# A change to a kernel

A Trainium2 kernel in Tile. Each change is traced through the code before it is run; then its result is given, and at the end why.

## The inputs

From the reference program:

~~~python
D_MODEL = 1024
BATCH = 1
SEQ = 4096
DEPTH = 1
DEC_BATCH = 8
DEC_SEQ = 8
PAST_LEN = 16384
PAGE_SIZE = 128
HEAD_DIM = 64
D_RWKV = D_MODEL // 2
D_ATTN = D_MODEL - D_RWKV
N_RWKV_HEADS = D_RWKV // HEAD_DIM
N_Q_HEADS = D_ATTN // HEAD_DIM
N_KV_HEADS = 2
Q_PER_KV = N_Q_HEADS // N_KV_HEADS
WINDOW = 128
D_DECAY_LORA = 64
D_AAA_LORA = 64
D_PLE = 256
D_SHIFT = 3 * D_RWKV + D_DECAY_LORA + D_AAA_LORA
D_KV = N_KV_HEADS * HEAD_DIM
D_IN = D_SHIFT + D_RWKV + D_ATTN + 2 * D_KV + D_ATTN
NORM_EPS = 1e-6
LNX_EPS = 64e-5
NEG_INF = -1e30
kernel_name = 'hymba_rwkv7_swa_sink_step'
_first_inputs = setup_inputs
_narrow_inputs = setup_inputs
~~~

The reference program's inputs, by name, type and shape:

~~~text
x_prompt: float32 [1, 4096, 1024]
x_sample: float32 [8, 8, 1024]
state_rwkv: float32 [1, 8, 8, 64, 64]
state_shift: float32 [1, 8, 1, 1664]
cache_k: float32 [1, 8, 128, 2, 64]
cache_v: float32 [1, 8, 128, 2, 64]
p_prompt: float32 [1, 1, 4096, 256]
p_sample: float32 [1, 8, 8, 256]
g_norm: float32 [1, 1024]
w_in: float32 [1, 1024, 3456]
mu_shift: float32 [1, 1664]
w0: float32 [1, 512]
w_dec2: float32 [1, 64, 512]
a0: float32 [1, 512]
w_a2: float32 [1, 64, 512]
k_k: float32 [1, 512]
k_a: float32 [1, 512]
r_k: float32 [1, 8, 64]
lnx_w: float32 [1, 512]
lnx_b: float32 [1, 512]
q_norm_w: float32 [1, 64]
k_norm_w: float32 [1, 64]
sinks: float32 [1, 8]
w_out: float32 [1, 1024, 1024]
g_ple: float32 [1, 1024]
w_ple_gate: float32 [1, 1024, 1024]
w_ple_proj: float32 [1, 256, 1024]
~~~

## The kernel

This version passes the check below. Parts that the changes do not touch are left out, as marked.

~~~python
import heapq
from contextlib import ExitStack
import numpy as np
import concourse.bass as bass
import concourse.tile as tile
from concourse import mybir
from concourse.masks import make_identity
from concourse._compat import with_exitstack
F32 = mybir.dt.float32
F32R = mybir.dt.float32r
F16 = mybir.dt.float16
BF16 = mybir.dt.bfloat16
I32 = mybir.dt.int32
U32 = mybir.dt.uint32
# ... lines 15 to 24 left out
GN = 2
AB = 5
SUP = 256
# ... lines 28 to 31 left out
RSQRT_MAGIC = 1597463007.0
V_MU = 0
V_W0 = 13
V_A0 = 17
V_KK = 21
V_KA = 25
V_RK = 29
V_GN = 33
V_GP = 41
# ... lines 41 to 54 stand in the diff
def shape_constants():
    r = np.arange(128)[:, None] % 64
    c = np.arange(64)[None, :]
    f = lambda m: np.broadcast_to(m, (128, m.shape[1])).astype(np.float32)
    cm = np.zeros((128, M_ALL), np.float32)
    def put(col, m):
        cm[:, col:col + m.shape[1]] = f(m)
# ... lines 62 to 70 stand in the diff
    for i, b in enumerate((1, 2, 4, 8, 16, 32)):
        put(M_LEV + 64 * i, f((r // (2 * b) == c // (2 * b)) & (r // b != c // b) & (c < r)) - eye)
    t = np.arange(SUP)[None, :]
    put(M_RST, f(t % CH != 0))
    put(M_RSTS, f(c % 8 != 0))
    put(M_IND, (np.arange(128)[:, None] // 64 == np.arange(2)[None, :]))
    put(M_BROW, f(r // 8 == np.arange(8)[None, :]))
    q = np.arange(128)[:, None]
# ... lines 79 to 81 left out
class Pools:
    def __init__(self, by_tag, other):
        self.by_tag, self.other = by_tag, other
    def tile(self, shape, dt, tag, **kw):
        return self.by_tag.get(tag, self.other).tile(shape, dt, tag=tag, **kw)
# ... lines 87 to 107 left out
def hybrid_step(ctx: ExitStack, tc: tile.TileContext, I, O):
    nc = tc.nc
    T = I["x"].shape[0]
    NSUP = T // SUP
    NT = T // 128
    vec, act, pool, pe, sync = nc.vector, nc.scalar, nc.gpsimd, nc.tensor, nc.sync
    cst = ctx.enter_context(tc.tile_pool(name="cst", bufs=1))
    drp = ctx.enter_context(tc.tile_pool(name="drp", bufs=1, space=DRAM))
    def bc(ap, n):
        return ap.rearrange("p (a o) -> p a o", o=1).to_broadcast([ap.shape[0], ap.shape[1], n])
    def bcm(ap, n):
        return ap.rearrange("p (o a) -> p o a", o=1).to_broadcast([ap.shape[0], n, ap.shape[1]])
# ... lines 120 to 122 left out
    with tc.high_priority(offset=3000):
        sync.dma_start(vecs, I["vecs"])
    def vcol(c):
        return vecs[:, c:c + 1]
    wsl = ctx.enter_context(tc.tile_pool(name="wsl", bufs=1))
# ... lines 128 to 131 left out
    y_d = [drp.tile([SUP, 512], F32, name=f"y_d{j}") for j in range(NSUP)]
    y_d.append(drp.tile([NS, 512], F32, name="y_ds"))
    q_d = [drp.tile([128, NQ], F32, name=f"q_d{i}") for i in range(NT)]
    q_d.append(drp.tile([NS, NQ], F32, name="q_ds"))
    z_d = [drp.tile([128, DM], F32, name=f"z_d{i}") for i in range(NT)]
    z_d.append(drp.tile([NS, DM], F32, name="z_ds"))
    def together(calls, after=()):
        for i, (out, lhs, rhs) in enumerate(calls):
            ins = pe.matmul(out, lhs, rhs, start=True, stop=True)
            follow(ins, i, after)
    def alternate(a, b):
        return [x for pair in zip(a, b) for x in pair]
    def follow(ins, i, after=()):
# ... lines 145 to 150 left out
    def rsqrt_steps(tmp, x, y, scale, floor_, eps, who=""):
        p, n = x.shape[0], x.shape[1]
        xx = tmp.tile([128, 10], F32, tag="rs_x" + who, name="rs_x", bufs=2)[:p, :n]
        xh = tmp.tile([128, 10], F32, tag="rs_h" + who, name="rs_h", bufs=2)[:p, :n]
        t = tmp.tile([128, 10], F32, tag="rs_t" + who, name="rs_t", bufs=2)[:p, :n]
        a = tmp.tile([128, 10], F32, tag="rs_a" + who, name="rs_a", bufs=2)[:p, :n]
# ... lines 157 to 161 left out
        pool.tensor_scalar(xh, xx, -0.5, 0.0, ALU.mult, ALU.add)
        for it in range(3):
            pool.tensor_tensor(t, a, a, ALU.mult)
            pool.tensor_tensor(t, t, xh, ALU.mult)
            pool.tensor_scalar(t, t, 1.0, 1.5, ALU.mult, ALU.add)
            pool.tensor_tensor(y if it == 2 else a, t, a, ALU.mult)
    def rsqrt_column(tmp, x, y, scale, eps):
        p = x.shape[0]
# ... lines 170 to 176 left out
    def col_max(tmp, ps, mx, out):
        m = tmp.tile([128, 1], F32, tag="cm_m", name="cm_m", bufs=1)
        vec.tensor_reduce(m, mx, AX.X, ALU.max, apply_absolute_value=True)
        vec.tensor_scalar(m, m, 1e-30, None, ALU.max)
        ex = tmp.tile([128, 256], F32, tag="nex", name="cm_x", bufs=1)[:, 0:128]
# ... lines 182 to 184 left out
    def weight_scale(tmp, psum, mx, g, ng, col, post):
        if g is not None:
            m3 = mx.rearrange("p (g k) -> p g k", k=KT)
            vec.tensor_tensor(m3, m3, bcm(g, ng), ALU.mult)
        top = tmp.tile([128, 1], F32, tag="sw_t", name="sw_t", bufs=1)
# ... lines 190 to 192 left out
        gs = tmp.tile([128, KT], F32, tag="sw_g", name="sw_g", bufs=2)
# ... lines 194 to 200 left out
    def split(st, gs, hi, lo):
        act.activation(hi, st, AF.Copy, scale=gs)
        vec.scalar_tensor_tensor(lo, st, gs, hi, ALU.mult, ALU.subtract)
    def resident_weights(tmp, psum, W, src, groups, gcol, temp, cols, post):
        parts, S = {}, []
        for i, (a, b) in enumerate(groups):
# ... lines 207 to 210 left out
            def peak(k, d):
                if k == 0:
                    d["mx"] = tmp.tile([128, KT], F32, tag="sw_r", name="sw_r", bufs=4)
# ... lines 214 to 216 left out
            def convert(k, d, i=i, a=a, b=b):
                st, gs = d[k], d["gs"][:, k:k + 1]
                v = W[k][:, a:b].bitcast(F16)
# ... lines 220 to 226 left out
    def streamed_weights(tmp, psum, src, c0, groups, gcol, col, post, after=None):
# ... lines 228 to 237 left out
        def peak(k, g):
            if not d:
                d["mx"] = tmp.tile([128, 2 * KT], F32, tag="sw_m", name="sw_m", bufs=1)
# ... lines 241 to 249 left out
        def convert(k, g):
            a, b = groups[g]
            st = fetch(k, g)
            w = wsl.tile([128, 512], F32, tag="parts", name="parts", bufs=2).bitcast(F16)[:, 0:2 * (b - a)].rearrange(
# ... lines 254 to 256 left out
            if k % 2 == 0:
                wd[k // 2, g] = drp.tile([128, 2, 2, b - a], F16, name=f"wd{col}_{k}{g}")
# ... lines 259 to 263 left out
    def read_weights(wd, kk, g):
        n = wd[kk, g].shape[-1]
        w = ring().rearrange("p k n -> p (k n)").bitcast(F16)[:, 0:4 * n].rearrange("p (k i n) -> p k i n", k=2, i=2)
# ... lines 267 to 270 left out
    def embed_scales(tmp, psum):
        srcs = [(0, I["pT"], k, a, min(a + 512, T)) for k in range(2) for a in range(0, T, 512)]
        srcs += [(0, I["psT"], k, 0, NS) for k in range(2)]
        srcs += [(1, I["w_proj"], k, a, a + 512) for k in range(2) for a in (0, 512)]
        d, L = {}, []
        first = [min(i for i, x in enumerate(srcs) if x[0] == w) for w in range(2)] + [len(srcs)]
        def peak(i, w, src, k, a, b):
            if not d:
                d["mx"] = tmp.tile([128, 2 * KT + 8], F32, tag="sw_p", name="sw_p", bufs=1)
# ... lines 280 to 282 left out
        def scale():
            top = tmp.tile([128, 2], F32, tag="sw_q", name="sw_q", bufs=1)
# ... lines 285 to 290 left out
        for i, x in enumerate(srcs):
# ... lines 292 to 294 left out
    def phase1():
        with ExitStack() as es:
            sp = [es.enter_context(tc.tile_pool(name=f"p1{n}", bufs=2)) for n in "bcde"]
            ck = es.enter_context(tc.tile_pool(name="p1k", bufs=1))
            pg = es.enter_context(tc.tile_pool(name="p1g", bufs=1, space=PSUM))
            pw = es.enter_context(tc.tile_pool(name="p1w", bufs=1, space=PSUM))
            pm = es.enter_context(tc.tile_pool(name="p1m", bufs=2, space=PSUM))
            pi = es.enter_context(tc.tile_pool(name="p1i", bufs=2, space=PSUM))
            pc = es.enter_context(tc.tile_pool(name="p1h", bufs=1, space=PSUM))
            py = es.enter_context(tc.tile_pool(name="p1y", bufs=1, space=PSUM))
            cm = ck.tile([128, M_END], F32, name="cm")
            sync.dma_start(cm, I["masks"][:, 0:M_END])
# ... lines 307 to 322 stand in the diff
            def more_mbd():
                t = [wsl.tile([128, 512], F32, tag="prep", name="mbd", bufs=2).bitcast(F16).rearrange(
                    "p (m t) -> p m t", t=128) for i in range(2)]
# ... lines 326 to 333 stand in the diff
            vec.tensor_scalar(dv[:, 17:21], vecs[:, V_A0:V_A0 + 4], 0.5, None, ALU.mult)
            vec.tensor_scalar(dv[:, 21:25], vecs[:, V_KA:V_KA + 4], 0.5, None, ALU.mult)
# ... lines 336 to 348 stand in the diff
            sync.dma_start(lnb, I["lnx_b"])
            shin = ck.tile([128, NFB, 8], F32, name="shin")
            sync.dma_start(shin, I["shift"])
            carry = ck.tile([128, NFB], F32, name="carry")
            pool.memset(carry, 0.0)
# ... lines 354 to 360 stand in the diff
            for a in range(M_END, M_ALL, 512):
                b = min(a + 512, M_ALL)
# ... lines 363 to 368 stand in the diff
                if i > 1 and k < KT - 1:
                    return None
                if i == 0:
                    tag, bufs = ("AR", AB) if k < AB else ("UV", 3)
                else:
                    tag, bufs = ("TM", "LA")[k // 4] if i == 1 else "Ar", 4
                return sb.tile([128, 512], F32, tag=tag, name="wt", bufs=bufs)
            steps1, W1 = resident_weights(sb, mps, WS, I["w_in"], G1, V_GN, temp1, D1, 1.0 / XS)
            steps2, wdq = streamed_weights(sb, mps, I["w_in"], DSH, G2, V_GN, 2, 1.0 / XS)
            steps3, wdz = streamed_weights(sb, mps, I["w_in"], DSH + NQ, G3, V_GN, 4, 1.0 / XS)
            steps4, wdo = streamed_weights(sb, mps, I["w_out"], 0, G3, None, 6, 0.5, LAST)
            steps5, wdg = streamed_weights(sb, mps, I["w_gate"], 0, G3, V_GP, 8, 1.0 / XS, LAST)
# ... lines 381 to 387 left out
            def group_tile(u, key, shape, bufs):
                g = GD.setdefault(u // GN, {})
                if key not in g:
                    g[key] = sb.tile(shape, F32, tag=key, name=key, bufs=bufs)
# ... lines 392 to 398 left out
            NEXT = dict(zip(ORDER, ORDER[1:]))
# ... lines 400 to 402 left out
            SD = {}
            READM = []
            def info(j):
                smp = j == NSUP
                return smp, (NS if smp else SUP), (1 if smp else 4)
            def x_tok(j, h):
                smp, n, nch = info(j)
                n = NS if smp else 128
                if j == ORDER[0]:
                    xt = sb.tile([128, 256], F32, tag="krv"[h % 3], name="xtok", bufs=3)[:n]
                else:
                    xt = sb.tile([128, 256], F32, tag="xtok", name="xtok", bufs=XT)[:n]
                r0 = 0 if smp else j * SUP + 128 * (h // 4)
                sync.dma_start(xt, I["xs" if smp else "x"][r0:r0 + n, 256 * (h % 4):256 * (h % 4) + 256])
                SD.setdefault(j, {})["x", h] = xt
            def x_feat(j, k):
                smp, n, nch = info(j)
                xf = sb.tile([128, 2, SUP], F32, tag="xf", name="xf", bufs=2)[:, :, :n]
                src = I["xsT"] if smp else I["xT"][:, j * SUP:(j + 1) * SUP]
                sync.dma_start(xf, src[128 * k:128 * k + 256].rearrange("(k p) t -> p k t", p=128))
                SD.setdefault(j, {})["xf", k] = xf
            def x_stats(j):
                L = []
                smp, n, nch = info(j)
                d = SD.setdefault(j, {})
                np_ = NS if smp else 128
                nh = 1 if smp else 2
                ss2 = sb.tile([128, 2, 4], F32, tag="ss2", name="ss2")[:np_, :nh]
                ss = sb.tile([128, 2], F32, tag="ss", name="ss")[:np_, :nh]
                def sq(h):
                    act.activation(d["x", h], d["x", h], AF.Square, accum_out=ss2[:, h // 4, h % 4:h % 4 + 1])
# ... lines 434 to 437 left out
                rs = sb.tile([128, 2], F32, tag="rs", name="rs")[:np_, :nh]
                def rstd():
                    vec.tensor_reduce(ss, ss2, AX.X, ALU.add)
                    rsqrt_steps(sb, ss, rs, 1.0 / DM, None, 1e-6)
                L.append((3.0, rstd))
                def spread():
                    ps = pg.tile([128, SUP], F32, tag="g", name="rb_ps")
                    for h in range(nh):
                        ex = sb.tile([128, 128], F32, tag="rex", name="rex", bufs=1)
                        vec.tensor_copy(ex[:np_], rs[:, h:h + 1].to_broadcast([np_, 128]))
                        pe.transpose(ps[:, h * 128:h * 128 + np_], ex[:np_], ident[:np_, :np_])
                    rb = sb.tile([128, SUP], F32, tag="rb", name="rb", bufs=1)[:, :n]
                    act.activation(rb, ps[:, :n], AF.Copy, scale=XS)
                    d["rb"] = rb
                L.append((1.0, spread))
                return L
            def x_split(j, k):
                smp, n, nch = info(j)
                d = SD[j]
                xf, rb = d["xf", k], d["rb"]
                t, bufs = ("s", 4) if smp else ("", XB)
                xh = sb.tile([128, 2, n], F16, tag="xh" + t, name="xh", bufs=bufs)
                xl = sb.tile([128, 2, n], F16, tag="xl" + t, name="xl", bufs=bufs)
                vec.tensor_tensor(xf, xf, bcm(rb, 2), ALU.mult)
                act.activation(xh, xf, AF.Copy)
                vec.tensor_tensor(xl, xf, xh, ALU.subtract)
                for i in range(2):
                    d["xh", k + i], d["xl", k + i] = xh[:, i], xl[:, i]
                if k + 4 < KT:
                    x_feat(j, k + 4)
            def gemm(j, blk, fin):
                smp, n, nch = info(j)
                st = {}
                def part(k):
                    if k == 0:
                        st["ps"] = pg.tile([128, SUP], F32, tag="g", name="g_ps")[:, :n]
                    xh, xl = SD[j]["xh", k], SD[j]["xl", k]
                    pos = 0 if blk == 12 else 3 * (blk % 4) + (2, 1, 3)[blk // 4]
                    grp = max(pos - 1, 0) // 3
                    wh, wl = W1[k, grp]
                    c = 128 * pos - G1[grp][0]
                    cs = slice(c, c + 128)
                    ps = st["ps"]
                    pe.matmul(ps, wh[:, cs], xh, start=k == 0, stop=False)
                    pe.matmul(ps, wh[:, cs], xl, start=False, stop=False)
                    LAST["g"] = pe.matmul(ps, wl[:, cs], xh, start=False, stop=k == KT - 1)
# ... lines 484 to 489 left out
            def shift(j, blk, ps, out):
                smp, n, nch = info(j)
# ... lines 492 to 494 left out
                act.activation(out, ps, AF.Copy, scale=om)
                if smp:
                    pv = ps.rearrange("p (b t) -> p b t", t=8)
                    ov = out.rearrange("p (b t) -> p b t", t=8)
                    vec.scalar_tensor_tensor(ov[:, :, 1:8], pv[:, :, 0:7], mud, ov[:, :, 1:8], ALU.mult, ALU.add)
                    vec.scalar_tensor_tensor(ov[:, :, 0], shin[:, blk, :], mu, ov[:, :, 0], ALU.mult, ALU.add)
                    act.activation(shin[:, blk, :], pv[:, :, 7], AF.Copy, scale=d1)
                else:
                    vec.scalar_tensor_tensor(out[:, 1:n], ps[:, 0:n - 1], mud, out[:, 1:n], ALU.mult, ALU.add)
                    vec.scalar_tensor_tensor(out[:, 0:1], carry[:, blk:blk + 1], mu, out[:, 0:1], ALU.mult, ALU.add)
                    act.activation(carry[:, blk:blk + 1], ps[:, n - 1:n], AF.Copy, scale=d1)
# ... lines 506 to 519 stand in the diff
                        shift(j, blk, ps, t)
# ... lines 521 to 534 stand in the diff
                    READM.append(act.activation(ta, ps2, AF.Tanh, scale=0.5, bias=dcol(17 + p)))
                    d["L"], d["ta"] = th, ta
                    pool.tensor_scalar(th, th, -0.5 * EXP_M_HALF, -0.5 * EXP_M_HALF, ALU.mult, ALU.add)
                L = gemm(j, 12, lora)
                for p in range(4):
                    L += gemm(j, 4 + p, fin(p, "k", 4 + p))
                    L.append((0.0, lambda p=p: dec(p)))
                    L += gemm(j, p, fin(p, "r", p))
                    last = gemm(j, 8 + p, fin(p, "v", 8 + p))
                    L += last
                return L
            def stage_w(j):
                halves = [(j, 0), (j, 1)] + ([(NSUP, 0)] if j == ORDER[0] else [])
                L = []
                def part(k, i, g, st):
                    jj, h = halves[i]
                    d, m = SD[jj], NS if jj == NSUP else 128
                    if k == 0:
                        st["ps"] = pw.tile([128, 512], F32, tag="w", name="w_ps")[:m, :st["n"]]
                    if i == 0 and k % 2 == 0:
                        st["w", k // 2] = read_weights(wdq if g < 2 else wdz, k // 2, g % 2)
                    xh, xl = d["xh", k][:, 128 * h:128 * h + m], d["xl", k][:, 128 * h:128 * h + m]
# ... lines 557 to 559 left out
                    for x, i in ((xh, 0), (xl, 0), (xh, 1)):
                        for a in range(0, st["n"], c):
                            pe.matmul(st["ps"][:, a:a + c], x, w[:, k % 2, i, a:a + c], start=k == 0 and x is xh and i == 0 and a == 0, stop=k == KT - 1 and i == 1 and a + c == st["n"])
                def fin(i, g, st):
# ... lines 564 to 566 left out
                    if g < 2:
                        act.activation(z, st["ps"], AF.Copy, scale=dsc[:m, 2:3])
                    else:
                        act.activation(z, st["ps"], AF.Tanh, scale=dsc[:m, 5:6])
                        vec.scalar_tensor_tensor(z, z, 1.0, st["ps"], ALU.add, ALU.mult)
                    act.dma_start((q_d if g < 2 else z_d)[i][:, a:b], z)
                for g, (a, b) in enumerate(G2 + G3):
                    st = {"n": b - a}
                    for i, (jj, h) in enumerate(halves):
# ... lines 576 to 585 left out
            def stage_c(u):
                j, p = units[u]
                smp, n, nch = info(j)
                d = UD[u]
                nb = 8 if smp else 4
                sg = n // nb
                hw = NS if smp else 128
                nh = 1 if smp else 2
# ... lines 594 to 596 left out
                def s1():
                    sq = sb.tile([128, SUP], F32, tag="fc", name="sq", bufs=2)[:, :n]
# ... lines 599 to 601 left out
                    vec.tensor_tensor_scan(lw, rsts if smp else rst, lw, 0.0, ALU.mult, ALU.add)
# ... lines 603 to 612 left out
                def s3():
# ... lines 614 to 622 left out
                    f = sb.tile([128, SUP], F32, tag="fc", name="fac", bufs=2)[:, :n]
# ... lines 624 to 627 left out
                def s3a():
                    d["k2"] = sb.tile([128, SUP], F32, tag="k2", name="k2", bufs=1)[:, :n]
                L.append((0.0, s3a))
                L.append((1.0, s3))
                def s4():
                    AR = sb.tile([128, 4, 2, CH], F32, tag="AR", name="AR", bufs=AB)
                    BK = sb.tile([128, 4, 2, CH], F32, tag="BK", name="BK", bufs=3)
                    d["AR"], d["BK"] = AR, BK
                    if smp:
# ... lines 637 to 643 left out
                    for q in range(2):
                        qs = slice(64 * q, 64 * q + 64)
                        d["w_ab"].append(pool.tensor_tensor(bk[1 - q][qs], c_seg(d["k2"])[qs], c_seg(d["L"])[qs], ALU.mult))
                    vec.scalar_tensor_tensor(d["r"], d["r"], vcol(V_RK + p), d["k2"], ALU.mult, ALU.mult)
                L.append((1.0, s4))
                def s5():
                    ex = sb.tile([128, 256], F32, tag="nex", name="nex", bufs=1).rearrange(
# ... lines 651 to 653 left out
                    ps = pm.tile([128, SUP], F32, tag="m", name="nb_ps")
# ... lines 655 to 659 left out
                def s6():
                    vec.tensor_tensor(d["ta"], d["ta"], d["k"], ALU.mult)
                    d["w_ab"].append(vec.tensor_tensor(d["art"], c_seg(d["k"]), d["P"][:, :, 0:sg], ALU.mult))
                    for q in range(2):
                        qs = slice(64 * q, 64 * q + 64)
                        d["w_ab"].append(vec.tensor_tensor(d["bk"][q][qs], c_seg(d["ta"])[qs], c_seg(d["L"])[qs], ALU.mult))
                L.append((1.0, s6))
                def s8():
# ... lines 668 to 670 left out
                    bo = group_tile(u, "bo", [128, GN, nch], 3)
                    for q in range(2):
                        os_ = slice(64 - 64 * q, 128 - 64 * q)
                        for h in range(min(nch, 2)):
                            last = act.activation(bo[os_, h::2], pb[64 * h:64 * h + 64, :nh, q], AF.Copy)
# ... lines 676 to 678 left out
                def s9():
# ... lines 680 to 684 left out
                    if smp:
                        d["s0"] = (UV.rearrange("p c q f -> p (c q f)")[:, 128:512].rearrange("p (b v) -> p b v", v=64),
                                   d["AR"][:, 1])
                        src = I["srwkv"][p].rearrange("p (b v) -> p b v", v=64)
                        sync.dma_start(d["s0"][0], src[:, 0:6])
                        sync.dma_start(d["s0"][1], src[:, 6:8])
                    for q in range(2):
                        os_ = slice(64 - 64 * q, 128 - 64 * q)
                        for r in range(min(nch, 2)):
                            last = act.activation(UV[os_, r:nch:2, q, :],
                                                  ps[64 * r:64 * r + 64, :nh, 64 * q:64 * q + 64], AF.Copy)
# ... lines 696 to 698 left out
            HALF = [slice(0, 64), slice(64, 128)]
            READ = []
            def stage_d(g):
                us = [g * GN + i for i in range(GN)]
                j = units[us[0]][0]
                smp, n, nch = info(j)
                ds = [UD[u] for u in us]
                d = GD[g]
                nb = GN * nch
                L = []
                def a0():
                    for e in ds:
                        e["LA"] = sb.tile([128, 2, 4, 64], F32, tag="LA", name="LA", bufs=4)
                        e["Ar"] = sb.tile([128, 2, 4, 64], F32, tag="Ar", name="Ar", bufs=4)
                    d["Nf"] = nf[1 if smp else 0]
                L.append((0.0, a0))
                def with_states(e):
                    ps = pi.tile([128, 8, 2, 8], F32, tag="i", name="x_ps")
                    AR = e["AR"]
                    for b in range(8):
                        sv = e["s0"][0][:, b] if b < 6 else e["s0"][1][:, b - 6]
                        for qs in HALF:
                            pe.matmul(ps[qs, b], sv[qs], AR[qs, 0, :, 8 * b:8 * b + 8], start=True, stop=True)
                    READ.append(act.activation(AR[:, 2].rearrange("p i (b t) -> p b i t", t=8), ps, AF.Copy))
                if smp:
                    for e in ds:
                        L.append((0.5, lambda e=e: with_states(e)))
                def tmat(i):
                    e = ds[i]
                    pss = [pm.tile([128, 4, 128], F32, tag="m", name="t_ps") for q in range(2)]
# ... lines 729 to 742 stand in the diff
                            act.activation(e["LA"][qs, q], e["AR"][qs, :, 0, :], AF.Copy)
                for i in range(GN):
                    L.append((1.76, lambda i=i: tmat(i)))
                def m0():
                    Nf = d["Nf"][:, :nb]
                    if j == LATER and len(mbd) == 1:
                        more_mbd()
                    M = d["M"] = [x[:, :nb] for x in mbd[g % len(mbd)]]
                    for q, hs in enumerate(HALF):
                        own = slice(64 * q, 64 * q + 64)
                        act.activation(M[0][hs, :, own], Nf[hs], AF.Copy)
                        vec.tensor_tensor(M[1][hs, :, own], Nf[hs], M[0][hs, :, own], ALU.subtract)
                    if len(mbd) > 1:
                        DG = wsl.tile([128, 512], F32, tag="parts", name="DG", bufs=2).bitcast(F16).rearrange(
                            "p (a m t) -> p a m t", a=2, t=64)
                    else:
                        DG = sb.tile([128, 2, GN * 4, 64], F16, tag="DG", name="DG", bufs=2)[:, :, :nb]
                    vec.tensor_tensor(DG[:, 1], Nf, bcm(mg1, nb), ALU.mult)
                    d["DG"] = DG
                L.append((1.2, m0))
                def tmt(e):
                    ps = pm.tile([128, 4, 128], F32, tag="m", name="bk_ps")
                    for c in range(nch):
                        pe.transpose(ps[:, c, :], e["BK"][:, c].rearrange("p a t -> p (a t)"), ident)
                    e["TM"] = sb.tile([128, 4, 2, 64], F32, tag="TM", name="TM", bufs=4)
                    READM.append(act.activation(e["TM"][:, :nch].rearrange("p c q f -> p c (q f)"), ps[:, :nch], AF.Copy))
                for e in ds:
                    L.append((0.45, lambda e=e: tmt(e)))
                def mm(ps, lhs, rhs, fixed=False):
                    return [(ps[hs, m, :], lhs[hs, m, :], rhs[hs] if fixed else rhs[hs, m, :])
                            for m in range(nb) for hs in HALF]
                def mmd(ps, part, rhs):
                    together([(ps[:, m, :], d["M"][part][:, m], rhs(m)) for m in range(nb)])
                def mm2(ps, lhs1, lhs2, rhs, after):
                    i = 0
                    for m in range(nb):
                        for lhs, first in ((lhs1, True), (lhs2, False)):
                            for hs in HALF:
                                follow(pe.matmul(ps[hs, m, :], lhs[hs, m, :], rhs[hs, m, :], start=first, stop=not first),
# ... lines 782 to 785 left out
                def f16t(tag, bufs):
                    return sb.tile([128, GN * 4, 64], F16, tag=tag, name=tag, bufs=bufs)[:, :nb]
                def lev1():
                    ps = psn()
                    mmd(ps, 0, lambda m: eye16)
                    READ.append(vec.tensor_tensor(d["DG"][:, 0], ps, bcm(msk[1], nb), ALU.mult))
                L.append((0.6, lev1))
                def levz(b):
# ... lines 794 to 796 left out
                    READ.append(vec.tensor_tensor(Z, ps, bcm(msk[b], nb), ALU.mult))
                    d["Z"] = Z
                def levd(b):
                    DG, Z = d["DG"], d["Z"]
                    DN = sb.tile([128, 2, GN * 4, 64], F16, tag="DG", name="DG", bufs=2)[:, :, :nb]
                    p0, p1 = psn("dg_ps"), psn("dg_ps")
                    together(alternate(mm(p1, Z, DG[:, 1]), mm(p0, DG[:, 1], Z)), READ[-2:])
                    READ.append(act.activation(DN[:, 0], p0, AF.Copy))
                    READ.append(act.activation(DN[:, 1], p1, AF.Copy))
                    d["DG"] = DN
                levels = (2, 4) if smp else (2, 4, 8, 16, 32)
# ... lines 808 to 811 left out
                def lastd():
# ... lines 813 to 815 left out
                    READ.append(act.activation(d["D6"], ps, AF.Copy))
                L.append((0.6, lastd))
                def nz():
# ... lines 819 to 824 left out
                    READ.append(vec.tensor_tensor(Zf, ps, bcm(mfin, nb), ALU.mult))
                    d["Zf"] = Zf
                L.append((1.2, nz))
                def lastg():
                    ps = psn()
                    together(mm(ps, d["D6"], eye16, fixed=True))
                    d["G6"], d["Zh"], d["Zl"] = f16t("G6", 1), f16t("Z", 3), f16t("Zl", 1)
                    d["w_z"] = [act.activation(d["G6"], ps, AF.Copy)]
                    READ.append(d["w_z"][0])
                    act.activation(d["Zh"], d["Zf"], AF.Copy)
                    d["w_z"].append(vec.tensor_tensor(d["Zl"], d["Zf"], d["Zh"], ALU.subtract))
                L.append((0.6, lastg))
                def ng():
# ... lines 838 to 840 left out
                    READ.append(act.activation(G, ps, AF.Copy))
# ... lines 842 to 844 left out
            def stage_e(g):
                us = [g * GN + i for i in range(GN)]
                j = units[us[0]][0]
                smp, n, nch = info(j)
# ... lines 849 to 852 left out
                nb = GN * nch
                L = []
                UV, G, P = d["UV"], d["G"], d["Pe"]
                def y0():
                    d["yc"] = sb.tile([128, GN * 4, 64], F32, tag="yc", name="yc", bufs=1)[:, :nb]
                    d["y"] = d["yc"].rearrange("p (i c) f -> p i c f", c=nch)
                    d["ybank"] = py.tile([128, 2, 2, GN, 64], F32, tag="y", name="y_ps")
                    for q, hs in enumerate(HALF):
                        if smp:
                            pool.memset(UV[hs, :, 0, q], 0.0)
                        else:
                            d["w_uv"] = [act.activation(UV[hs, :, 0, q], S[sg][hs], AF.Copy)]
# ... lines 865 to 867 left out
                def u0(c):
                    ps = chunk_ps("u0_ps")
                    together([(ps[hs, i], e["LA"][:, q, c], UV[:, i, c, q])
                              for i, e in enumerate(ds) for q, hs in enumerate(HALF)], d["w_uv"])
                    us_ = sb.tile([128, GN, 64], F32, tag="us", name="us", bufs=1)
                    act.activation(us_, ps, AF.Copy)
                    d["us"] = us_
                def u1(c):
                    ps = chunk_ps("u1_ps")
                    d["yps"] = d["ybank"][:, c % 2]
                    together(alternate([(ps[hs, i], G[hs, i * nch + c, :], d["us"][hs, i])
                                        for i in range(GN) for hs in HALF],
                                       [(d["yps"][HALF[1 - q], 0, i], e["AR"][hs, c, 1, :], UV[hs, i, c, q])
                                        for i, e in enumerate(ds) for q, hs in enumerate(HALF)]))
                    for q, hs in enumerate(HALF):
                        d["w_uv"] = [act.activation(UV[hs, :, c, q], ps[hs], AF.Copy)]
                def st_(c):
                    ps = chunk_ps("s_ps")
                    together(alternate([(ps[hs, i], e["TM"][:, c, q], UV[:, i, c, q])
                                        for i, e in enumerate(ds) for q, hs in enumerate(HALF)],
                                       [(d["yps"][HALF[1 - q], 1, i], e["Ar"][:, q, c], UV[:, i, c, q])
                                        for i, e in enumerate(ds) for q in range(2)]), d["w_uv"])
                    t = sb.tile([128, GN, 64], F32, tag="sp", name="sp", bufs=1)
                    vec.tensor_tensor(t, ps, S[sg], ALU.add)
                    if c + 1 < nch:
                        for q, hs in enumerate(HALF):
# ... lines 894 to 900 left out
                def sample(i):
                    e, p = ds[i], pairs[i]
                    LA, Ar, AR, BK, TM = (e[x] for x in ("LA", "Ar", "AR", "BK", "TM"))
# ... lines 904 to 908 left out
                    for q in range(2):
                        qs, X = HALF[q], AR[HALF[q], 2]
# ... lines 911 to 953 left out
                def n2():
# ... lines 955 to 958 left out
                    rs = sb.tile([128, GN * 4], F32, tag="yrs", name="yrs")[:, :nb]
# ... lines 960 to 962 left out
                def n3():
# ... lines 964 to 966 left out
                    for q in range(2):
                        os_ = HALF[1 - q]
# ... lines 969 to 974 left out
                    for i, p in enumerate(pairs):
                        cs, ms = slice(64 * p, 64 * p + 64), slice(i * nch, i * nch + nch)
# ... lines 977 to 1034 left out
            for j in ORDER:
                smp = j == NSUP
# ... lines 1037 to 1071 left out
    def phase_b():
        with ExitStack() as es:
            sp = [es.enter_context(tc.tile_pool(name=f"p2{n}", bufs=2)) for n in "naoh"]
# ... lines 1075 to 1077 left out
            class One:
                def tile(self, shape, dt, name):
                    return sp[0].tile(shape, dt, name=name, bufs=1)
            ck = One()
# ... lines 1082 to 1154 left out
            def stage_n(i):
# ... lines 1156 to 1158 left out
                def ssq():
                    sq = sb.tile([128, 640], F32, tag="sq", name="sq", bufs=1)[:n]
                    act.activation(sq, d["qkv"][:, 0:640], AF.Square)
                    ss = sb.tile([128, 16], F32, tag="ss", name="ss")[:n, :10]
# ... lines 1163 to 1219 left out
                def f():
                    d["qT"] = sb.tile([128, 8, 128], F16, tag="qT", name="qT")
                    sync.dma_start_transpose(out=d["qT"], in_=d["q16"].rearrange("p h a d -> p (h a d)"))
                    d["kT"] = sb.tile([128, 2, 2, 128], F16, tag="kT", name="kT", bufs=3)
                    sync.dma_start_transpose(out=d["kT"].rearrange("p g h t -> p (g h) t"),
                                             in_=d["k16"].rearrange("p g h a d -> p (g h a d)"))
# ... lines 1226 to 1241 left out
                        pp = pq.tile([128, 4, 128], F32, tag="sp", name="sp_ps")
# ... lines 1243 to 1308 left out
            def stage_s():
# ... lines 1310 to 1313 left out
                def kv():
# ... lines 1315 to 1327 left out
                    qs = sb.tile([128, 8, 4, 8], F32, tag="Pc", name="qs")
# ... lines 1329 to 1360 left out
                def pv():
# ... lines 1362 to 1379 left out
                    os_ = wsl.tile([128, 512], F32, tag="prep", name="osm", bufs=2)[:, 0:256].rearrange("p (b t) -> p b t", t=64)
# ... lines 1381 to 1403 left out
            def gemm(get, nk, n, L, fin):
                st = {}
                def part(k):
                    if k == 0:
                        st["ps"] = pg.tile([128, 512], F32, tag="g", name="g_ps")[:n]
                    h, l, wh, wl = get(k)
                    pe.matmul(st["ps"], h, wh, start=k == 0, stop=False)
                    pe.matmul(st["ps"], h, wl, start=False, stop=False)
                def low(k):
                    h, l, wh, wl = get(k)
# ... lines 1414 to 1421 left out
            def stage_o(i):
# ... lines 1423 to 1445 left out
                def fin(c):
                    def f(ps):
                        cs = slice(512 * c, 512 * c + 512)
                        if c == 0:
                            d["h"] = sb.tile([128, DM], F32, tag="h", name="h")[:n]
                        vec.scalar_tensor_tensor(d["h"][:, cs], ps, d["od"], d["x"][:, cs], ALU.mult, ALU.add)
                        if c == 1:
                            ss = sb.tile([128, 2], F32, tag="hs", name="hs")[:n, :1]
                            sq = sb.tile([128, DM], BF16, tag="sh", name="hsq")[:n]
                            act.activation(sq, d["h"], AF.Square, accum_out=ss)
                            rs = sb.tile([128, 2], F32, tag="hr", name="hr")[:n, :1]
                            rsqrt_column(sb, ss, rs, 1.0 / DM / XS / XS, 1e-6 / XS / XS)
                            d["th"], d["tl"] = split(d["h"], rs, n)
                            psplit()
# ... lines 1460 to 1463 left out
            def stage_h(i):
# ... lines 1465 to 1468 left out
                    def f(ps):
                        d["g", c] = sb.tile([128, 512], F32, tag="gt", name="gt")[:n]
                        act.activation(d["g", c], ps, AF.Tanh, scale=dsc[:n, 9:10])
                    return f
                def ple(c):
                    def f(ps):
                        cs = slice(512 * c, 512 * c + 512)
                        t = d["g", c]
                        vec.scalar_tensor_tensor(t, t, 1.0, ps, ALU.add, ALU.mult)
                        vec.scalar_tensor_tensor(t, t, dsc[:n, 18:19], d["h"][:, cs], ALU.mult, ALU.add)
                        dst = O["ys"] if i == NT else O["y"][i * 128:(i + 1) * 128]
                        sync.dma_start(dst[:, cs], t)
# ... lines 1481 to 1503 left out
def build(nc, shapes_in, shapes_out):
    I = {k: nc.dram_tensor(f"in_{k}_dram", s, F32, kind="ExternalInput").ap() for k, s in shapes_in.items()}
# ... lines 1506 to 1571 left out
~~~

## The check

Each version is built for the chip and then run in the instruction-level simulator with its race detector on. The run must end, and the outputs must be finite and agree with the reference within bounds. A version can fail by a data race, a semaphore race, a deadlock, NaN or inf, wrong values, a read of memory that it has not written, or a refusal by the build. The simulator fills memory that was never written with NaN and refuses most reads of bytes that still belong to an earlier tile. Tile gives a tile its slot at its first write; tiles of one tag take their slots in the order in which the code first writes them, while other ready work may be reordered; a deadlock over slots is found when the kernel is built.

## Change 1, to the kernel above

~~~diff
--- before.py
+++ after.py
@@ -41,14 +41,16 @@
 V_QN = 49
 NVEC = 50
 M_LR = 0
-M_LRS = 128
-M_EYE = 256
-M_FIN = 320
-M_G1 = 384
-M_IND = 448
+M_LRS = 64
+M_IND = 128
 M_BROW = M_IND + 2
 M_END = M_BROW + 8
-M_LEV = M_END
+M_LRU = M_END
+M_LRSU = M_LRU + 64
+M_EYE = M_LRSU + 64
+M_FIN = M_EYE + 64
+M_G1 = M_FIN + 64
+M_LEV = M_G1 + 64
 M_RST = M_LEV + 6 * 64
 M_RSTS = M_RST + SUP
 M_ALL = M_RSTS + NS
@@ -62,9 +64,9 @@
     eye = f(r == c)
     seg = f(r // 8 == c // 8)
     put(M_LR, f(r < c))
-    put(M_LR + 64, f(r <= c))
+    put(M_LRU, f(r <= c))
     put(M_LRS, f(r < c) * seg)
-    put(M_LRS + 64, f(r <= c) * seg)
+    put(M_LRSU, f(r <= c) * seg)
     put(M_EYE, eye)
     put(M_FIN, f(c < r) - eye)
     put(M_G1, f((r // 2 == c // 2) & (r < c)) - eye)
@@ -307,16 +309,13 @@
             cm16 = ck.tile([128, M_ALL - M_END], F16, name="cm16")
             def mk(c, w=64):
                 return cm[:, c:c + w]
-            mlr, mlrs = mk(M_LR, 128), mk(M_LRS, 128)
-            eye, mfin, mg1 = mk(M_EYE), mk(M_FIN), mk(M_G1)
             mk16 = lambda c, w: cm16[:, c - M_END:c - M_END + w]
+            mlr, mlrs = (mk(M_LR), mk16(M_LRU, 64)), (mk(M_LRS), mk16(M_LRSU, 64))
+            eye16, mfin, mg1 = mk16(M_EYE, 64), mk16(M_FIN, 64), mk16(M_G1, 64)
             msk = {b: mk16(M_LEV + 64 * i, 64) for i, b in enumerate((1, 2, 4, 8, 16, 32))}
             rst, rsts = mk16(M_RST, SUP), mk16(M_RSTS, NS)
             ind2, brow = mk(M_IND, 2), mk(M_BROW, 8)
             nf = [ck.tile([128, GN * (4 if i == 0 else 1), 64], F32, name=f"nf{i}") for i in range(2)]
-            for t in nf:
-                pool.memset(t, 0.0)
-                vec.tensor_tensor(t, t, bcm(eye, t.shape[1]), ALU.subtract)
             mb0 = ck.tile([128, 2, GN * 4, 128], F16, name="mbd")
             pool.memset(mb0, 0.0)
             mbd = [[mb0[:, i] for i in range(2)]]
@@ -326,8 +325,6 @@
                 for x in t:
                     pool.memset(x, 0.0)
                 mbd.append(t)
-            eye16 = ck.tile([128, 64], F16, name="eye16")
-            vec.tensor_copy(eye16, eye)
             dv = ck.tile([128, 42], F32, name="dv")
             vec.tensor_scalar(dv[:, 0:13], vecs[:, V_MU:V_MU + 13], -1.0, 1.0, ALU.mult, ALU.add)
             vec.tensor_scalar(dv[:, 13:17], vecs[:, V_W0:V_W0 + 4], 0.5, None, ALU.mult)
@@ -336,13 +333,14 @@
             vec.tensor_scalar(dv[:, 25:29], vecs[:, V_KA:V_KA + 4], -0.5, 1.0, ALU.mult, ALU.add)
             def dcol(c):
                 return dv[:, c:c + 1]
-            wlh = ck.tile([128, 512], F32R, name="wlh")
-            wll = ck.tile([128, 512], F32R, name="wll")
-            wl = sp[0].tile([128, 512], F32, tag="z", name="wl")
-            sync.dma_start(wl[0:64], I["w_dec2"])
-            sync.dma_start(wl[64:128], I["w_a2"])
-            act.activation(wlh, wl, AF.Copy)
-            vec.tensor_tensor(wll, wl, wlh.bitcast(F32), ALU.subtract)
+            wlr = []
+            for x in ("w_dec2", "w_a2"):
+                w2 = ck.tile([128, 512], F32R, name=x)
+                wl = sp[0].tile([128, 512], F32, tag="z", name="wl")
+                sync.dma_start(wl[0:64], I[x])
+                act.activation(w2[0:64], wl[0:64], AF.Copy)
+                vec.tensor_tensor(w2[64:128], wl[0:64], w2[0:64].bitcast(F32), ALU.subtract)
+                wlr.append(w2)
             lnw = ck.tile([128, 256], F32, name="lnw")
             sync.dma_start(lnw, I["lnx_w"])
             lnb = ck.tile([128, 256], F32, name="lnb")
@@ -354,7 +352,7 @@
             G1 = [(0, 512), (512, 896), (896, 1280), (1280, DSH)]
             G2 = [(0, 384), (384, NQ)]
             mps = lambda: pm.tile([128, 128], F32, tag="m", name="cm_ps")
-            tags = [("z sw_m sw_t sw_g sw_r sw_p sw_q cm_m rex xtok xf ss2 ss rs rb xh xl xhs xls rs_x rs_h rs_t rs_a lor t1 t2", sp[0]),
+            tags = [("z sw_m sw_t sw_g sw_r sw_p sw_q cm_m rex xtok xf ss2 ss rs rb xh xl xhs xls rs_x rs_h rs_t rs_a t10 t11 t20 t21", sp[0]),
                     ("k r v L ta fc nk rs_xc rs_hc rs_tc rs_ac k2 P nex", sp[1]),
                     ("BK DG Z D6 Zf G6 Zl", sp[2])]
             sb = Pools({t: p for names, p in tags for t in names.split()}, sp[3])
@@ -363,6 +361,9 @@
                 t = sb.tile([128, 512], F32, tag="z", name="mt")
                 sync.dma_start(t[:, 0:b - a], I["masks"][:, a:b])
                 vec.tensor_copy(cm16[:, a - M_END:b - M_END], t[:, 0:b - a])
+            for t in nf:
+                pool.memset(t, 0.0)
+                vec.tensor_tensor(t, t, bcm(eye16, t.shape[1]), ALU.subtract)
             LAST = {}
             D1 = (0, 10, 12, 14)
             def temp1(i, k):
@@ -506,14 +507,19 @@
             def stage_b(j):
                 smp, n, nch = info(j)
                 def lora(ps):
-                    lr = sb.tile([128, SUP], F32, tag="lor", name="lor", bufs=1)[:, :n]
+                    lr = sb.tile([128, SUP], F32, tag="nex", name="lor", bufs=1)[:, :n]
                     shift(j, 12, ps, lr)
                     act.activation(lr[0:64], lr[0:64], AF.Tanh)
-                    t1 = sb.tile([128, SUP], F32R, tag="t1", name="t1", bufs=1)[:, :n]
-                    t2 = sb.tile([128, SUP], F32R, tag="t2", name="t2", bufs=1)[:, :n]
-                    act.activation(t1, lr, AF.Copy)
-                    vec.tensor_tensor(t2, lr, t1.bitcast(F32), ALU.subtract)
-                    SD[j]["lor"] = t1, t2
+                    SD[j]["lor"] = []
+                    for i, hs in enumerate((slice(0, 64), slice(64, 128))):
+                        t1 = sb.tile([128, SUP], F32R, tag=f"t1{i}", name="t1", bufs=1)[:, :n]
+                        t2 = sb.tile([128, SUP], F32R, tag=f"t2{i}", name="t2", bufs=1)[:, :n]
+                        os_ = slice(64 - 64 * i, 128 - 64 * i)
+                        act.activation(t1[hs], lr[hs], AF.Copy)
+                        act.activation(t1[os_], lr[hs], AF.Copy)
+                        vec.tensor_tensor(t2[hs], lr[hs], t1[hs].bitcast(F32), ALU.subtract)
+                        vec.tensor_tensor(t2[os_], lr[hs], t1[hs].bitcast(F32), ALU.subtract)
+                        SD[j]["lor"].append((t1, t2))
                 def fin(p, key, blk):
                     def f(ps):
                         t = sb.tile([128, SUP], F32, tag=key, name=key, bufs=3)[:, :n]
@@ -521,14 +527,13 @@
                         UD.setdefault(4 * j + p, {})[key] = t
                     return f
                 def dec(p):
-                    t1, t2 = SD[j]["lor"]
                     d = UD[4 * j + p]
                     ps = pm.tile([128, SUP], F32, tag="m", name="d_ps")[:, :n]
                     ps2 = pm.tile([128, SUP], F32, tag="m", name="a_ps")[:, :n]
                     cs = slice(p * 128, p * 128 + 128)
-                    for i, (w, t) in enumerate(((wlh, t1), (wlh, t2), (wll, t1))):
-                        for o, hs in ((ps, slice(0, 64)), (ps2, slice(64, 128))):
-                            pe.matmul(o, w[hs, cs], t[hs], start=i == 0, stop=i == 2)
+                    for o, w, ts in zip((ps, ps2), wlr, SD[j]["lor"]):
+                        for i, t in enumerate(ts):
+                            pe.matmul(o, w[:, cs], t, start=i == 0, stop=i == 1)
                     th = sb.tile([128, SUP], F32, tag="L", name="L")[:, :n]
                     READM.append(act.activation(th, ps, AF.Tanh, scale=0.5, bias=dcol(13 + p)))
                     ta = sb.tile([128, SUP], F32, tag="ta", name="ta")[:, :n]
@@ -729,14 +734,14 @@
                     together([(pss[q][:, c, :], e["BK"][qs, c].rearrange("p a t -> p (a t)"),
                                e["AR"][qs, c].rearrange("p a t -> p (a t)"))
                               for c in range(nch) for q, qs in enumerate(HALF)], e["w_ab"] + READM[-2:])
-                    mk_ = mlrs if smp else mlr
+                    mk0, mk1 = mlrs if smp else mlr
                     for q, qs in enumerate(HALF):
                         os_, ps = HALF[1 - q], pss[q]
-                        vec.copy_predicated(d["Nf"][qs, i * nch:(i + 1) * nch], bcm(mk_[qs, 0:64].bitcast(U32), nch),
+                        vec.copy_predicated(d["Nf"][qs, i * nch:(i + 1) * nch], bcm(mk0[qs].bitcast(U32), nch),
                                             ps[qs, :nch, 0:64])
-                        vec.tensor_tensor(e["LA"][os_, q, :nch], ps[os_, :nch, 0:64], bcm(mk_[os_, 0:64], nch), ALU.mult)
+                        vec.tensor_tensor(e["LA"][os_, q, :nch], ps[os_, :nch, 0:64], bcm(mk0[os_], nch), ALU.mult)
                         READM.append(vec.tensor_tensor(e["Ar"][:, q, :nch], ps[:, :nch, 64:128],
-                                                      bcm(mk_[:, 64:128], nch), ALU.mult))
+                                                      bcm(mk1, nch), ALU.mult))
                         if smp:
                             pool.memset(e["LA"][qs, q, :nch], 0.0)
                         else:
~~~

### Trace

1. The diff, in order.
- Mask columns are renumbered. Constants M_LRU and M_LRSU are new, and M_EYE, M_FIN and M_G1 move above M_END.
- `put` targets follow the new names.
- `mlr`, `mlrs` become pairs (F32 half, F16 half). `eye16`, `mfin`, `mg1` become F16 slices of `cm16`. The early `nf` fill and the old `eye16` tile go.
- `wlh`, `wll` are replaced by `wlr`, two F32R tiles of [128,512] in `ck`.
- Tag list: `lor t1 t2` become `t10 t11 t20 t21` in sp[0].
- The `nf` fill comes after the `cm16` load loop.
- `lora` puts `lr` on tag `nex` and writes four operand tiles.
- `dec` issues four matmuls of K=128 instead of six of K=64.
- `tmat` reads `mk0`, `mk1`.

2. Mask layout. M_LR=0, M_LRS=64, M_IND=128, M_BROW=130, M_END=138. Then M_LRU=138, M_LRSU=202, M_EYE=266, M_FIN=330, M_G1=394, M_LEV=458, M_RST=842, M_RSTS=1098, M_ALL=1162 with NS=64. Each put is 64 wide except M_IND (2), M_BROW (8), M_RST (256) and M_RSTS (64), so no two overlap. The old M_LEV was also 458, so M_LEV and all above it keep their places.

3. Is all of `cm16` loaded? Its width is 1162-138 = 1024. `range(138, 1162, 512)` gives a=138 with b=650, then a=650 with b=1162. The writes are columns 0:512 and 512:1024, with no gap. `eye16` is columns 128:192, `mfin` 192:256, `mg1` 256:320, and the first level mask starts at 320. `cm` takes columns 0:138 by `sync.dma_start(cm, I["masks"][:, 0:M_END])`, which covers M_LR, M_LRS, IND and BROW.

4. Is `eye16` read before it is written? The views are made early, but the first printed reader is `vec.tensor_tensor(t, t, bcm(eye16, ...), ALU.subtract)`, which now stands after the loop. `nf` is [128,8,64] and [128,2,64]; each is memset in full and then becomes -eye. The later readers `lev1` and `lastg` are in stage_d. No printed line still uses the removed name `eye`.

5. Do F16 masks change numbers or break a rule? The values are 0, 1 and -1, exact in F16. The multiplies with `mfin` and `mk1` take a PSUM F32 input and an SBUF F16 mask. `DG[:, 1]` takes `Nf` and `mg1`, both in SBUF from partition 0. The predicate that is bitcast to U32 stays in F32: `mk0` is `mk(M_LR)` or `mk(M_LRS)`, so its 4-byte elements line up with `Nf`. Had it been F16 the bitcast would have halved the width, but only the second half of each pair is F16.

6. `tmat` meaning. The old `mk_[:, 0:64]` held r<c and `mk_[:, 64:128]` held r<=c. Now `mk0` is r<c and `mk1` comes from M_LRU with r<=c; the sample forms carry `seg` on both. The shapes are mk0[qs] [64,64] broadcast over nch, and mk1 [128,64] broadcast over nch, against ps[:, :nch, 64:128]. They match for nch 4 and 1.

7. `wlr`. For each x, `wl[0:64]` is filled by DMA and only those rows are read. ACT writes `w2[0:64]` rounded to F32R, and the vector engine writes `w2[64:128] = wl - w2[0:64]`. Both inputs start at partition 0, so the different-quadrant hazard that the Trainium skill describes on its VectorE page does not arise. The output starts at 64. The new `ck` names `w_dec2` and `w_a2` differ; would one bufs=1 pool merge them? The two `nf{i}` tiles are made in the same way by a comprehension and live together, so the name separates them.

8. `lora`, i=0: hs=0:64, os_=64:128. `t1` gets hi(lr[0:64]) in both halves and `t2` gets lr minus hi in both halves. i=1: hs=64:128, os_=0:64, and the a-part lands in both halves. The subtract inputs are `lr[hs]` and `t1[hs]`, both at 0 or both at 64, never mixed; os_ appears only as an output. All 128 rows of every tile are written over the n columns that `dec` reads. The cross-half copy starts at 0 or 64 with 64 rows, the shape of ACT writes such as `bo[os_, h::2]` from `pb`.

9. `dec`, by algebra. Contraction over 128 rows of w2 = (Whi; Wlo) with t1 = (hi; hi) gives Whi·hi + Wlo·hi. With t2 = (lo; lo) it adds Whi·lo + Wlo·lo. The sum is W·lr, with one small term more than before. `zip((ps, ps2), wlr, lor)` pairs ps with w_dec2 and the tanh part, ps2 with w_a2 and the a part. For both, i=0 has start and i=1 has stop, in separate `m` slots, so neither group's start clears the other's bits (the PSUM page of the Trainium skill ties a clear to one bank). All operands are F32R and written as F32R.

10. Tag `nex` with bufs=1 now serves `cm_x`, `nex` and `lor`. Can a holder outlive its closure? `lr` is created, written by `shift`, and last read by the subtracts inside `lora`. `ex` in `col_max` and in `s5` are local names; their middle lines are left out, but no printed line stores `ex` in a dict. Each lifetime therefore ends before the next first write in code order, and a wait on this slot points only backwards. All three are 256 F32 columns, or 128 used of them, and all go through `sb` to sp[1], so the slot size stays.

11. Tags `t10..t21` with bufs=1: they are first written in lora(j) and last read in dec(3) of the same j. The tile handles sit in SD[j]["lor"], reset to [] once per j. The next lora writes after those decs if stage_b lists run one after another, the lifetime t1 and t2 already had. The driver loop is left out. f"t1{i}" yields exactly the listed names, so all four go to sp[0].

12. Space per partition. `cm` goes from 1832 to 552 bytes, `cm16` from 1408 to 2048, and `eye16` loses 128; with padding to 32 that is 3392 to 2624, minus 768. `lor`, t1, t2 were 3072 and the four tiles are 4096, plus 1024. `wlr` matches `wlh` and `wll`. Net is +256 bytes. The total cannot be formed from the printed lines, so a small doubt stays.

13. Moved fills: `nf` is written by gpsimd and then vector in one tracked tile, and `tmat` writes it much later. Tile orders these accesses. No wait was hand-written in the removed lines.

14. Weighing. No fault follows from any printed line. The riskiest new access is the shared single `nex` slot taken by `lr`, closed by all uses of `lr` lying inside `lora`. Next is the F16 `eye16` read by the `nf` fill, closed by the fill's place after the load loop. What remains is 256 bytes of growth against an unknown margin. The forecast is that the version passes.

Verdict before the run: it passes the check (chance of passing: 86 in 100).

### Result

The version passed the check.

## Why change 1 passed

A near version read memory that it had not written, or went out of bounds:

~~~text
RuntimeError: Attempt to read data for sbuf tensor cm16_197 (id: 18) accessed memory that's uninitialized
~~~

From that version to this one:

~~~diff
--- before.py
+++ after.py
@@ -317,7 +317,4 @@
             ind2, brow = mk(M_IND, 2), mk(M_BROW, 8)
             nf = [ck.tile([128, GN * (4 if i == 0 else 1), 64], F32, name=f"nf{i}") for i in range(2)]
-            for t in nf:
-                pool.memset(t, 0.0)
-                vec.tensor_tensor(t, t, bcm(eye16, t.shape[1]), ALU.subtract)
             mb0 = ck.tile([128, 2, GN * 4, 128], F16, name="mbd")
             pool.memset(mb0, 0.0)
@@ -365,4 +362,7 @@
                 sync.dma_start(t[:, 0:b - a], I["masks"][:, a:b])
                 vec.tensor_copy(cm16[:, a - M_END:b - M_END], t[:, 0:b - a])
+            for t in nf:
+                pool.memset(t, 0.0)
+                vec.tensor_tensor(t, t, bcm(eye16, t.shape[1]), ALU.subtract)
             LAST = {}
             D1 = (0, 10, 12, 14)
~~~

The place that could most easily have broken is the first reader of `cm16`. The old fill subtracted `eye`, a slice of `cm`, which `sync.dma_start(cm, I["masks"][:, 0:M_END])` had already filled. The change puts M_EYE at 266, above M_END at 138, so the mask becomes `eye16 = mk16(M_EYE, 64)`, columns 128:192 of `cm16`. Only `vec.tensor_copy(cm16[:, a - M_END:b - M_END], t[:, 0:b - a])` writes those bytes, and it stands further down. The old separate write `vec.tensor_copy(eye16, eye)` is gone too.

The near version kept the `for t in nf` loop above that copy. Its read of `eye16` then came first in the code. Tile records dependencies on earlier writes and does not turn a later write into a producer, and the run reported `cm16_197` "uninitialized". The message names the tensor but not the reader. The moved loop is the only difference, so its subtract is the reader.

In this version the fill follows the load loop. The copies cover 0:512 and 512:1024, the whole width of 1024, so every mask slice has a writer before its first printed reader. The `copy_predicated` predicate stays in F32 `cm`, so its U32 bitcast keeps one word per element. The deciding rule is write before read in code order; the check's text and the message give the failure, a read of memory that it has not written.

The trace in hindsight. The forecast was right. Step 4 decided it: it asked whether `eye16` is read before it is written, and closed that with the place of the `nf` fill after the load loop; step 3 supplied the full coverage, 138 to 650 and 650 to 1162. The sums recount: 3392 to 2624 bytes in `ck` with padding, plus 1024 because four operand tiles (4096) replace `lor`, `t1` and `t2` (3072), a net growth of 256. Step 10 rested partly on left-out lines of `col_max` and `s5`, and step 11 on the left-out driver loop. The pass settles the space doubt for the build, and that the `nex` and `t10` to `t21` slots do not deadlock there. Behaviour on a chip is not run.

To carry over. When a constant moves from a tile loaded early to one filled by a later loop, find every reader of the new slice, setup code included, and check that it stands after the copy that writes those columns.
